# A change to a kernel

A Trainium2 kernel in raw Bass. Each change is traced through the code before it is run; then its result is given, and at the end why.

## The inputs

From the reference program:

~~~python
D_MODEL = 1024
BATCH = 1
SEQ = 256
DEPTH = 1
CHUNK = 64
Q_BLOCK = 128
DSA_HEADS = 8
DSA_HEAD_DIM = D_MODEL // DSA_HEADS
IDX_HEADS = 8
IDX_DIM = 64
IDX_TOPK_MAX = 256
GLA_HEADS = 4
GLA_DK = D_MODEL // 2 // GLA_HEADS
GLA_DV = D_MODEL // GLA_HEADS
GATE_RANK = 16
GATE_TAU = 16.0
N_EXPERTS = 32
TOP_K = 4
D_FF = D_MODEL
SWIGLU_LIMIT = 7.0
SWIGLU_ALPHA = 1.702
EXPERT_BLOCK = 128
EPS = 1e-6
IN_SIZES = (DSA_HEADS * DSA_HEAD_DIM, DSA_HEADS * DSA_HEAD_DIM, DSA_HEADS * DSA_HEAD_DIM,
            IDX_HEADS * IDX_DIM, IDX_DIM, IDX_HEADS,
            GLA_HEADS * GLA_DK, GLA_HEADS * GLA_DK, GLA_HEADS * GLA_DV, GLA_HEADS * GLA_DV,
            GATE_RANK, D_MODEL, D_MODEL)
IN_WIDTH = sum(IN_SIZES)
kernel_name = 'hybrid_dsa_gla_moe_adaln_block'
_drawn_inputs = setup_inputs
def setup_inputs(seed: int = 0) -> dict:
    key = jax.random.key(seed)
    ks = jax.random.split(key, 24)
    D = D_MODEL
    def nrm(k, shape, scale):
        return jax.random.normal(k, shape, jnp.float32) * scale
    return {
        'x': nrm(ks[0], (BATCH, SEQ, D), 1.0),
        'c': nrm(ks[1], (BATCH, D), 1.0),
        'w_ada': nrm(ks[2], (DEPTH, D, 6 * D), D ** -0.5),
        'b_ada': nrm(ks[3], (DEPTH, 6 * D), 0.02),
        'norm1_g': 1.0 + nrm(ks[4], (DEPTH, D), 0.02),
        'w_in': nrm(ks[5], (DEPTH, D, IN_WIDTH), D ** -0.5),
        'w_gate_lr': nrm(ks[6], (DEPTH, GATE_RANK, GLA_HEADS * GLA_DK), GATE_RANK ** -0.5),
        'b_gate': nrm(ks[7], (DEPTH, GLA_HEADS * GLA_DK), 0.1),
        'gla_norm_g': 1.0 + nrm(ks[8], (DEPTH, GLA_DV), 0.02),
        'w_branch_a': nrm(ks[9], (DEPTH, DSA_HEADS * DSA_HEAD_DIM, D), (DSA_HEADS * DSA_HEAD_DIM) ** -0.5),
        'w_branch_b': nrm(ks[10], (DEPTH, GLA_HEADS * GLA_DV, D), (GLA_HEADS * GLA_DV) ** -0.5),
        'w_out': nrm(ks[11], (DEPTH, D, D), D ** -0.5),
        'norm2_g': 1.0 + nrm(ks[12], (DEPTH, D), 0.02),
        'router_w': nrm(ks[13], (DEPTH, D, N_EXPERTS), D ** -0.5),
        'router_b': nrm(ks[14], (DEPTH, N_EXPERTS), 0.01),
        'w_gate_up': nrm(ks[15], (DEPTH, N_EXPERTS, D, 2 * D_FF), D ** -0.5),
        'b_gate_up': nrm(ks[16], (DEPTH, N_EXPERTS, 2 * D_FF), 0.02),
        'w_down': nrm(ks[17], (DEPTH, N_EXPERTS, D_FF, D), D_FF ** -0.5),
        'b_down': nrm(ks[18], (DEPTH, N_EXPERTS, D), 0.02),
        'final_g': 1.0 + nrm(ks[19], (D,), 0.02),
    }
def setup_inputs(seed=0):
    import zlib
    import numpy as np
    out = dict(_drawn_inputs(seed))
    spreads = {}
    factors = {'gla_norm_g': 3.889,
     'b_gate_up': 6.732,
     'b_down': 8.0,
     'final_g': 7.897,
     'router_b': 3.764}
    for name, (base, spread) in spreads.items():
        noise = np.random.default_rng([zlib.crc32(name.encode()), seed]).standard_normal(out[name].shape)
        drawn = base * np.exp(spread * noise) if base else spread * noise
        out[name] = __import__('jax').numpy.asarray(drawn.astype(out[name].dtype))
    for name, factor in factors.items():
        out[name] = (out[name] * factor).astype(out[name].dtype)
    return out
~~~

## The kernel

This version passes the check below. Parts that the changes do not touch are left out, as marked.

~~~python
from contextlib import ExitStack
import concourse.bass as bass
from concourse import mybir
F32 = mybir.dt.float32
I32 = mybir.dt.int32
BF16 = mybir.dt.bfloat16
ALU = mybir.AluOpType
ACT = mybir.ActivationFunctionType
AX = mybir.AxisListType
ds = bass.ds
P = 128
CHUNK = 64
EPS = 1e-6
IDX_DIM = 64
GATE_TAU = 16.0
TOP_K = 4
LIMIT = 7.0
ALPHA = 1.702
HIDDEN = -1.0e30
GONE = -3.0e38
PAD = -2.0e38
SLOTS = 64
PLAN = (
# ... lines 24 to 42 left out
NUMBER = {name: n for n, (name, _) in enumerate(PLAN)}
TAKER = dict(PLAN)
TAKEN = [t for t in PLAN[:10] if t[0][:2] != "xT"] + [t for t in PLAN[:10] if t[0][:2] == "xT"] + PLAN[10:]
OUT_COUNT = {name: 1 + sum(1 for _, w in TAKEN[:n] if w == who) for n, (name, who) in enumerate(TAKEN)}
PIECES = (
# ... lines 48 to 55 left out
PIECE_NO = {(kind, c): n for n, (kind, c, _) in enumerate(PIECES)}
def hybrid_block(nc, x, c, w_ada, b_ada, norm1_g, w_in, w_gate_lr, b_gate, gla_norm_g, w_branch_a, w_branch_b, w_out,
                 norm2_g, router_w, router_b, w_gate_up, b_gate_up, w_down, b_down, final_g, out):
    _, T, D = x.shape
    TT, KT = T // P, D // P
    H = D // P
    IH = 8
    GH = 4
    DV = D // GH
    NCH = T // CHUNK
    RANK = w_gate_lr.shape[1]
    E = w_gate_up.shape[1]
    MAXB = E + T * TOP_K // SLOTS
# ... lines 69 to 75 left out
    def columns(w, a, n):
        return w[0, :, a:a + n].rearrange("(k p) n -> p k n", p=P)
    def piece_source(kind, i):
        w = {"ada": w_ada, "wa": w_branch_a, "wb": w_branch_b, "wo": w_out}.get(kind, w_in)
        return columns(w, col.get(kind, 0) + 512 * i, 512)
    with ExitStack() as ctx:
        KB = 1024
        base = 16512
        def sb(name, at_kb, shape, dt=F32):
            return nc.alloc_sbuf_tensor_at(name, shape, dt, offset=base + int(at_kb * KB))
        def sem(name):
            return ctx.enter_context(nc.semaphore(name))
        piece = [sb(f"piece{i}", 16 * i, [P, KT, 512]) for i in range(NP2)]
        gu_slot = [sb(f"gu_slot{j}", 8 * j, [P, 2048]) for j in range(8)]
# ... lines 90 to 93 left out
        G = sb("G", 72, [P, GH * T])
# ... lines 95 to 98 left out
        S = [None, sb("S1", 72, [P, GH * DV]), sb("S2", 84, [P, GH * DV]), sb("S3", 92, [P, GH * DV])]
# ... lines 100 to 103 left out
        AT = sb("AT", 96, [P, 512])
        qiT = sb("qiT", 98, [P, IH // 2, T])
        kiT = sb("kiT", 102, [P, T])
        xs = sb("xs", 104, [P, TT, D])
# ... lines 108 to 133 left out
        gt2 = sb("gt2", 180, [P, D])
# ... lines 135 to 141 left out
        ident = sb("ident", 194, [P, P])
        ones = sb("ones", 194.5, [P, P])
        inv32 = sb("inv32", 195, [P, P])
        stack = sb("stack", 197.0, [P, 32])
        before = sb("before", 195.5, [P, P])
# ... lines 147 to 151 left out
        def small(name, shape, dt=F32):
            n = 1
            for s in shape[1:]:
                n *= s
            t = sb(name, m_at[0], shape, dt)
            m_at[0] += (n * 4 + 31) // 32 * 32 / KB
            assert base + m_at[0] * KB <= 229368
            return t
# ... lines 160 to 174 left out
        sq = small("sq", [P, 8])
        sqe = small("sqe", [P, 8])
        root = small("root", [P, 8])
        rs = small("rs", [P, 8])
        rt_a = small("rt_a", [P, 8])
        rt_b = small("rt_b", [P, 8])
        lg = sb("lg", 152, [P, TT, E + TOP_K])
        lgw = sb("lgw", 152.5, [P, TT, E + TOP_K])
        r8 = sb("r8", 153, [P, TT, 8])
        nr8 = sb("nr8", 153.25, [P, TT])
        chosen = sb("chosen", 153.5, [P, TT, E])
        eexp = sb("eexp", 153.75, [P, TT, E])
        wts = sb("wts", 154, [P, TT, E])
        slot_id = sb("slot_id", 154.25, [P, TT, E])
        blocks = sb("blocks", 154.5, [P, E])
        blk_t = sb("blk_t", 154.75, [P, E])
        cum = sb("cum", 155, [P, E])
        cumx = sb("cumx", 155.25, [P, E])
        le = sb("le", 155.5, [MAXB + 1, E])
        eofc = sb("eofc", 155.75, [MAXB + 1, 1])
        eofw = sb("eofw", 159, [MAXB + 1, 3 * E])
        steps8 = sb("steps8", 156, [P, T // SLOTS])
        over = sb("over", 156.25, [P, E, T // SLOTS])
        rpart = sb("rpart", 158, [P, T])
        eof = small("eof", [1, MAXB + 1])
        need_w = small("need_w", [1, MAXB + 1])
        table_e = small("table_e", [1, MAXB + 1], I32)
        table_w = small("table_w", [1, MAXB + 1], I32)
        table_used = small("table_used", [1, E], I32)
        table_n = small("table_n", [1, 1], I32)
        number = small("number", [P, 1])
        expert_no = small("expert_no", [3 * E, 1])
        of_block = small("of_block", [3 * E, MAXB + 1])
        primer = small("primer", [P, 14])
        usedf = small("usedf", [1, E])
        iota = small("iota", [P, SLOTS])
        warm = small("warm", [P, 2])
        acc = sb("acc", 120, [P, TT, D])
        xg = sb("xg", 128, [P, 4, P])
        gx = sb("gx", 130, [P, 512])
        gcl = sb("gcl", 132, [P, 512])
        sig = sb("sig", 134, [P, 512])
        ucl = sb("ucl", 136, [P, 512])
        act_t = sb("act_t", 138, [P, 512])
        actT = sb("actT", 140, [P, 4, P])
        ysb = sb("ysb", 142, [P, 512])
        sel = sb("sel", 144, [P, TT, SLOTS])
        selw = sb("selw", 144.5, [P, TT, 2, SLOTS])
        selwT = sb("selwT", 145.5, [P, T])
        wT = sb("wT", 147, [E, T])
        esel = sb("esel", 148, [3 * E, SLOTS], BF16)
        final = sb("final", 0, [P, TT, D])
        junk2 = sb("junk2", 160, [P, D])
        bank = [ctx.enter_context(nc.psum_tensor(f"bank{i}", [P, 512], F32)) for i in range(8)]
        sum_bank = [[bank[6], bank[7]], [bank[4], bank[5]]]
        tile_full = sem("tile_full")
        out_act = sem("out_act")
        out_dve = sem("out_dve")
        piece_in = [sem(f"piece_in{i}") for i in range(NP2)]
        x_in, c_in, g1_in, bcol_in, wsm_in, wgl_in, misc_in, late_in = (
# ... lines 235 to 248 left out
        eofc_ready = sem("eofc_ready")
        rneg_ready, rexp_ready, chosen_ready, wts_ready, tables_ready = (
            sem(n) for n in ("rneg_ready", "rexp_ready", "chosen_ready", "wts_ready", "tables_ready"))
        gu_in = [sem(f"gu_in{j}") for j in range(8)]
        dn_in = [sem(f"dn_in{j}") for j in range(4)]
        bgu_in, bd_in = sem("bgu_in"), sem("bd_in")
        gu_used = [sem(f"gu_used{j}") for j in range(8)]
        dn_used = [sem(f"dn_used{j}") for j in range(3)]
        bias3_ready = sem("bias3_ready")
        sel_ready, gath_full, gx_out, gxT_full, xg_out = (
            sem(n) for n in ("sel_ready", "gath_full", "gx_out", "gxT_full", "xg_out"))
        selw_ready, selwT_full, selw_out = sem("selw_ready"), sem("selwT_full"), sem("selw_out")
        gu_full, gcl_ready, ucl_ready, sig_ready, gs_ready, act_ready = (
            sem(n) for n in ("gu_full", "gcl_ready", "ucl_ready", "sig_ready", "gs_ready", "act_ready"))
        actT_full, actT_out, y_full, y_out, sc_full, acc_out = (
            sem(n) for n in ("actT_full", "actT_out", "y_full", "y_out", "sc_full", "acc_out"))
        numbers_ready = sem("numbers_ready")
        iota_ready, add_done = sem("iota_ready"), sem("add_done")
        fss_ready, fvar_ready, froot_ready, fin_ready, stored = (
            sem(n) for n in ("fss_ready", "fvar_ready", "froot_ready", "fin_ready", "stored"))
        def tile(name):
            return bank[NUMBER[name] % 8]
        def wait_tile(eng, name):
            eng.wait_ge(tile_full, NUMBER[name] + 1)
        def wait_out(eng, name):
            eng.wait_ge(out_act if TAKER[name] == "A" else out_dve, OUT_COUNT[name])
        class Steps:
            def __init__(self, eng, own):
                self.eng, self.own, self.count, self.last = eng, own, {}, None
            def __call__(self, ins, signal=None):
                signal = signal or self.own
                ins.then_inc(signal, 1)
                self.count[signal.name] = self.count.get(signal.name, 0) + 1
                self.last = (signal, self.count[signal.name])
            def settle(self):
                self.eng.wait_ge(*self.last)
        block = ctx.enter_context(nc.Block())
        @block.sync
        def _(sp):
            def load_expert_piece(e, j):
                if j < 8:
                    sp.dma_start(gu_slot[j][:], w_gate_up[0, e, j * P:(j + 1) * P, :] if isinstance(e, int) else
                                 w_gate_up[0, ds(e, 1), j * P:(j + 1) * P, :].rearrange("a p n -> p (a n)")).then_inc(gu_in[j], 16)
                else:
                    i = j - 8
                    rows = slice(2 * i * P, 2 * (i + 1) * P)
                    sp.dma_start(dn_slot[i][:], w_down[0, e, rows, :].rearrange("(i p) n -> p i n", p=P) if isinstance(e, int) else
                                 w_down[0, ds(e, 1), rows, :].rearrange("a (i p) n -> p (a i) n", p=P)).then_inc(dn_in[i], 16)
            for n, (kind, i, last) in enumerate(PIECES):
                if n >= NP2:
                    wait_tile(sp, PIECES[n - NP2][2])
                sp.dma_start(piece[n % NP2][:], piece_source(kind, i)).then_inc(piece_in[n % NP2], 16)
                if kind in ("wa", "wb"):
                    wait_tile(sp, "o3")
                    load_expert_piece(0, 8 + 2 * (kind == "wb") + i)
            for j in range(8):
                user = [last for n, (_, _, last) in enumerate(PIECES) if n % NP2 == j // 2][-1]
                wait_tile(sp, user)
                load_expert_piece(0, j)
            sp.wait_ge(tables_ready, 1)
            with sp.Fori(1, E) as e:
                free = sp.value_load(table_used[0:1, ds(e, 1)], min_val=1, max_val=MAXB + 1)
                for j in range(12):
                    here, used = (gu_in[j], gu_used[j]) if j < 8 else (dn_in[j - 8], (dn_used + [y_full])[j - 8])
                    sp.wait_ge(here, 16 * e)
                    sp.wait_ge(used, free)
                    load_expert_piece(e, j)
            sp.wait_ge(fin_ready, TT)
            sp.dma_start(out[0].rearrange("(t p) n -> p t n", p=P), final[:]).then_inc(stored, 16)
            sp.wait_ge(stored, 16)
        @block.gpsimd
        def _(pool):
            step = Steps(pool, pool_step)
            step(nc.gpsimd.memset(ident[:], 0.0))
            step(nc.gpsimd.memset(ones[:], 1.0))
            step(nc.gpsimd.memset(inv32[:], 1.0 / 32))
            step(nc.gpsimd.memset(stack[:], 0.0))
            step(nc.gpsimd.iota(iota[:], [[1, SLOTS]], base=0, channel_multiplier=0, allow_small_or_imprecise_dtypes=True))
            step.settle()
            step(nc.gpsimd.affine_select(out=ident[:], in_=ident[:], compare_op=ALU.not_equal, fill=1.0, base=0,
                                         pattern=[[-1, P]], channel_multiplier=1))
            for q in range(4):
                v = stack[32 * q:32 * q + 32, :]
                step.settle()
                step(nc.gpsimd.affine_select(out=v, in_=v, compare_op=ALU.not_equal, fill=1.0, base=0,
                                             pattern=[[-1, 32]], channel_multiplier=1))
            step.settle()
            step(nc.gpsimd.affine_select(out=before[:], in_=ones[:], compare_op=ALU.is_gt, fill=0.0, base=0,
                                         pattern=[[1, P]], channel_multiplier=-1))
            step(nc.gpsimd.memset(reset[:], 1.0))
            step.settle()
            step(nc.gpsimd.memset(reset[:].rearrange("p (c i) -> p c i", i=CHUNK)[:, :, 0:1], 0.0), consts_ready)
            wait_out(pool, "AT")
            for half in range(2):
                v = AT[64 * half:64 * half + 64, :].rearrange("p (c i) -> p c i", i=CHUNK)
                step(nc.gpsimd.affine_select(out=v, in_=v, compare_op=ALU.is_ge, fill=0.0, base=0,
                                             pattern=[[0, 2 * GH], [1, CHUNK]], channel_multiplier=-1), at_masked)
            wait_tile(pool, "ya3")
            pool.dma_start(sc2g[:], norm2_g[0:1, :].to_broadcast([P, D])).then_inc(g2_in, 16)
            for part, dst in ((2, gt1), (3, sh2), (5, gt2), (4, fgb)):
                pool.dma_start(dst[:], b_ada[0:1, part * D:(part + 1) * D].to_broadcast([P, D])).then_inc(brow_in, 16)
            wait_tile(pool, "yT3")
            for i in range(3):
                pool.dma_start(bgu[E * i:E * (i + 1), :], b_gate_up[0]).then_inc(bgu_in, 16)
            pool.dma_start(bd[:], b_down[0]).then_inc(bd_in, 16)
            wait_out(pool, "ab5")
            pool.dma_start(fgb[:], final_g.rearrange("(a n) -> a n", a=1).to_broadcast([P, D])).then_inc(fg_in, 16)
            wait_tile(pool, "wa3")
            step(nc.gpsimd.iota(steps8[:], [[SLOTS, T // SLOTS]], base=0, channel_multiplier=0,
                                allow_small_or_imprecise_dtypes=True))
            for i in range(3):
                step(nc.gpsimd.iota(expert_no[E * i:E * (i + 1), :], [[0, 1]], base=0, channel_multiplier=1,
                                    allow_small_or_imprecise_dtypes=True))
                step.settle()
            step(nc.gpsimd.iota(number[:], [[0, 1]], base=0, channel_multiplier=1,
                                allow_small_or_imprecise_dtypes=True), numbers_ready)
        @block.scalar
        def _(act):
            step = Steps(act, act_step)
            A = nc.scalar.activation
            act.dma_start(ccol[:], c[0].rearrange("(k p) -> p k", p=P), allow_slow_non_contiguous=True).then_inc(c_in, 16)
            act.dma_start(xs[:], x[0].rearrange("(t p) n -> p t n", p=P)).then_inc(x_in, 16)
            act.dma_start(bcol[:], b_ada[0, 0:2 * D].rearrange("(k p) -> p k", p=P), allow_slow_non_contiguous=True).then_inc(bcol_in, 16)
            act.dma_start(g1[:], norm1_g[0].rearrange("(k p) -> p k", p=P), allow_slow_non_contiguous=True).then_inc(g1_in, 16)
# ... lines 373 to 401 left out
            take("small", (kiT[0:64, :], tile("small")[0:64, 0:T], ACT.Copy, {}),
                 (kiT[64:P, :], tile("small")[0:64, 0:T], ACT.Copy, {}),
                 (wiT[:], tile("small")[64:64 + IH, 0:T], ACT.Copy, dict(scale=float(IH) ** -0.5)),
                 (lrT[:], tile("small")[96:96 + RANK, 0:T], ACT.Copy, {}))
# ... lines 406 to 418 left out
            step(A(softp[:], softp[:], ACT.Ln, bias=1.0), softp_ready)
            def take_qk(dst, kind, i):
                take(f"{kind}{i}", (dst[:, 2 * i:2 * i + 2, :].rearrange("p a b -> p (a b)"), tile(f"{kind}{i}")[:], ACT.Copy, {}))
            def take_rows(dst, kind, i):
                cc, t = divmod(i, TT)
                take(f"{kind}{i}", (dst[:, t, 512 * cc:512 * cc + 512], tile(f"{kind}{i}")[:], ACT.Copy, {}))
# ... lines 425 to 450 left out
            def exps(g):
                n, w = (4, P) if g < 2 else (2, 2 * P)
                act.wait_ge(nmx_ready, g + 1)
                for j in range(n):
                    ins = A(prob[g % 4][:, j * w:(j + 1) * w], prob[g % 4][:, j * w:(j + 1) * w], ACT.Exp,
                            bias=nmx[:, 4 * g + j:4 * g + j + 1], accum_out=esum[:, 4 * g + j:4 * g + j + 1])
                    step(ins, exp_ready if j == n - 1 else None)
            def gate_sig(i):
                cc, t = divmod(i, TT)
                wait_tile(act, f"gb{i}")
                step(A(yb[:, t, 512 * cc:512 * cc + 512], tile(f"gb{i}")[:], ACT.Sigmoid), gsig_ready)
            def take_probT(g):
                if g >= 4:
                    wait_tile(act, f"ya{g - 4}")
                take(f"pt{g}", (probT[g % 4][:], tile(f"pt{g}")[:], ACT.Copy, {}))
            def take_ya(i):
                t, half = divmod(i, 2)
                take(f"ya{i}", (yaT[:, 4 * half:4 * half + 4, t * P:(t + 1) * P],
                                tile(f"ya{i}")[:].rearrange("p (h q) -> p h q", h=4), ACT.Copy, {}))
# ... lines 470 to 494 left out
            take_ya(3)
            def take_sig(dst, kind, i):
                take(f"{kind}{i}", (dst[:, 2 * i:2 * i + 2, :].rearrange("p a b -> p (a b)"), tile(f"{kind}{i}")[:], ACT.Sigmoid, {}))
            def take_T(dst, kind, i):
                t, half = divmod(i, 2)
                take(f"{kind}{i}", (dst[:, 4 * half:4 * half + 4, t * P:(t + 1) * P],
                                    tile(f"{kind}{i}")[:].rearrange("p (h q) -> p h q", h=4), ACT.Copy, {}))
            def take_part(r):
                if r >= 2:
                    wait_tile(act, f"ab{r - 2}")
                take(f"ap{r}", (modq[r % 2][:], tile(f"ap{r}")[:], ACT.Copy, {}))
# ... lines 506 to 532 left out
            take("rp", (rpart[:], tile("rp")[:, 0:T], ACT.Copy, {}))
# ... lines 534 to 540 left out
            step(A(xg[:].rearrange("p j s -> p (j s)"), bank[3][:], ACT.Copy), xg_out)
            act.wait_ge(tables_ready, 1)
            nb = act.value_load(table_n[0:1, 0:1], min_val=1, max_val=MAXB)
            with act.Fori(0, nb) as g:
                g1_ = act.snap(g + 1)
                g2_ = act.snap(g + 2)
                act.wait_ge(gcl_ready, g1_)
                A(sig[:], gcl[:], ACT.Sigmoid, scale=ALPHA).then_inc(sig_ready, 1)
                act.wait_ge(gath_full, g2_)
                A(gx[:], bank[2][:], ACT.Copy).then_inc(gx_out, 1)
                act.wait_ge(gxT_full, g2_)
                A(xg[:].rearrange("p j s -> p (j s)"), bank[3][:], ACT.Copy).then_inc(xg_out, 1)
                act.wait_ge(actT_full, g1_)
                A(actT[:].rearrange("p c s -> p (c s)"), bank[4][:], ACT.Copy).then_inc(actT_out, 1)
                act.wait_ge(selwT_full, g1_)
                A(selwT[:], bank[1][:, 0:T], ACT.Copy).then_inc(selw_out, 1)
                act.wait_ge(y_full, g2_)
                A(ysb[:], bank[5][:], ACT.Copy).then_inc(y_out, 1)
            act.wait_ge(add_done, 1)
            for t in range(TT):
                step(A(junk2[:], xs[:, t, :], ACT.Square, accum_out=sq[:, t:t + 1]), fss_ready)
                step.settle()
            act.wait_ge(fvar_ready, 1)
            step(A(root[:, 0:TT], sqe[:, 0:TT], ACT.Sqrt), froot_ready)
        @block.vector
        def _(dve):
            V = nc.vector
            step = Steps(dve, dve_step)
            def chain(ins, signal=None):
                step(ins, signal)
                step.settle()
            def inverse_root(n, count, seen, var_ready, root_ready):
                dve.wait_ge(*seen)
                chain(V.tensor_scalar(sqe[:, 0:n], sq[:, 0:n], 1.0 / count, EPS, ALU.mult, ALU.add), var_ready)
                dve.wait_ge(root_ready, 1)
                chain(V.reciprocal(rt_a[:, 0:n], root[:, 0:n]))
                chain(V.tensor_tensor(rt_b[:, 0:n], rt_a[:, 0:n], rt_a[:, 0:n], ALU.mult))
                chain(V.tensor_tensor(rt_b[:, 0:n], rt_b[:, 0:n], sqe[:, 0:n], ALU.mult))
                chain(V.tensor_scalar(rt_b[:, 0:n], rt_b[:, 0:n], -0.5, 1.5, ALU.mult, ALU.add))
                chain(V.tensor_tensor(rs[:, 0:n], rt_a[:, 0:n], rt_b[:, 0:n], ALU.mult))
# ... lines 581 to 668 left out
            def logits(g):
# ... lines 670 to 673 left out
                if g >= 4:
                    wait_tile(dve, f"pt{g - 4}")
                wait_tile(dve, f"lg{g}")
                L = prob[g % 4][:].rearrange("p (h s) -> p h s", h=n)
                chain(V.scalar_tensor_tensor(L, tile(f"lg{g}")[:].rearrange("p (h s) -> p h s", h=n), float(P) ** -0.5,
# ... lines 679 to 681 left out
            def normalize(g):
                n, w = (4, P) if g < 2 else (2, T)
                dve.wait_ge(exp_ready, g + 1)
                chain(V.reciprocal(erec[:, 4 * g:4 * g + n], esum[:, 4 * g:4 * g + n]))
                for j in range(n):
                    step(V.tensor_scalar(prob[g % 4][:, j * w:(j + 1) * w], prob[g % 4][:, j * w:(j + 1) * w],
                                         erec[:, 4 * g + j:4 * g + j + 1], None, ALU.mult), prob_ready if j == n - 1 else None)
# ... lines 689 to 732 left out
            def take_wa(i):
                wait_tile(dve, f"wa{i}")
                wait_out(dve, f"ga{i}")
                step(V.tensor_tensor(mergedT[:, 2 * i:2 * i + 2, :].rearrange("p a b -> p (a b)"), tile(f"wa{i}")[:],
                                     gaT[:, 2 * i:2 * i + 2, :].rearrange("p a b -> p (a b)"), ALU.mult), out_dve)
            def take_wb(i):
                m = mergedT[:, 2 * i:2 * i + 2, :].rearrange("p a b -> p (a b)")
                wait_tile(dve, f"wb{i}")
                chain(V.tensor_tensor(tmp[:], tile(f"wb{i}")[:], gmT[:, 2 * i:2 * i + 2, :].rearrange("p a b -> p (a b)"),
                                      ALU.mult), out_dve)
                chain(V.tensor_tensor(m, m, tmp[:], ALU.add), merged_ready)
            def take_wo(i):
                cc, t = divmod(i, TT)
                xv = xs[:, t, 512 * cc:512 * cc + 512]
                wait_tile(dve, f"wo{i}")
                chain(V.tensor_tensor(tmp[:], tile(f"wo{i}")[:], gt1[:, 512 * cc:512 * cc + 512], ALU.mult), out_dve)
                chain(V.tensor_tensor(xv, xv, tmp[:], ALU.add), x2_ready)
# ... lines 750 to 812 left out
            for t in range(TT):
                chain(V.scalar_tensor_tensor(slot_id[:, t, :], cumx[:], float(SLOTS), tile("rt")[:, t * E:(t + 1) * E],
                                             ALU.mult, ALU.add), out_dve if t == 1 else None)
                chain(V.scalar_tensor_tensor(slot_id[:, t, :], slot_id[:, t, :], 1.0, chosen[:, t, :], ALU.add, ALU.mult))
                chain(V.tensor_scalar(slot_id[:, t, :], slot_id[:, t, :], -1.0, None, ALU.add))
            wait_tile(dve, "te")
            step(V.tensor_scalar(of_block[:], tile("te")[0:3 * E, 0:MAXB + 1], expert_no[:], None, ALU.is_equal))
            chain(V.tensor_scalar(eof[:], tile("te")[0:1, 0:MAXB + 1], float(E - 1), None, ALU.min), out_dve)
            step(V.tensor_copy(table_e[:], eof[:]))
            step(V.tensor_scalar(need_w[:], eof[:], 16.0, 16.0, ALU.mult, ALU.add))
            chain(V.tensor_scalar(usedf[:], cumx[0:1, :], 1.0, None, ALU.add))
            step(V.tensor_copy(table_w[:], need_w[:]))
            step(V.tensor_copy(table_used[:], usedf[:]))
            chain(V.tensor_copy(table_n[:], cum[0:1, E - 1:E]), tables_ready)
            def select(e):
                for t in range(TT):
                    ins = V.tensor_scalar(sel[:, t, :], iota[:], slot_id[:, t, ds(e, 1)], None, ALU.is_equal)
                ins.then_inc(sel_ready, 1)
            def select_weights(e, g):
                V.tensor_scalar(esel[:], ones[0:3 * E, 0:SLOTS], of_block[:, g], None, ALU.mult)
                for t in range(TT):
                    ins = V.tensor_scalar(selw[:, t, :, :], iota[:].unsqueeze(1).to_broadcast([P, 2, SLOTS]),
                                          slot_id[:, t, ds(e, 1)], wts[:, t, ds(e, 1)], ALU.is_equal, ALU.mult)
                ins.then_inc(selw_ready, 1)
            e0 = dve.value_load(table_e[0:1, 0:1], min_val=0, max_val=E - 1)
            select(e0)
            select_weights(e0, slice(0, 1))
            for n, s_ in enumerate(gu_used + dn_used + [y_full]):
                step(V.memset(primer[:, n:n + 1], 0.0), s_)
            for i in range(4):
                t, half = divmod(i, 2)
                wait_tile(dve, f"bs{i}")
                step(V.tensor_copy(acc[:, t, 512 * half:512 * half + 512], tile(f"bs{i}")[:]), out_dve)
            step(V.memset(primer[:, 13:14], 0.0), acc_out)
            step(V.memset(ysb[:], 0.0), y_out)
            step(V.memset(selwT[:], 0.0), selw_out)
            def add_rows():
                for t in range(TT):
                    for q in range(2):
                        dst = acc[:, t, 512 * q:512 * q + 512]
                        ins = V.tensor_tensor(dst, dst, sum_bank[t][q][:], ALU.add)
                ins.then_inc(acc_out, 1)
            nb = dve.value_load(table_n[0:1, 0:1], min_val=1, max_val=MAXB)
            with dve.Fori(0, nb) as g:
                g1_ = dve.snap(g + 1)
                e = dve.value_load(table_e[0:1, ds(g + 1, 1)], min_val=0, max_val=E - 1)
                dve.wait_ge(gath_full, g1_)
                dve.wait_ge(selw_ready, g1_)
                V.tensor_scalar(iota[:], iota[:], float(SLOTS), None, ALU.add).then_inc(iota_ready, 1)
                dve.wait_ge(iota_ready, g1_)
                select(e)
                dve.wait_ge(sc_full, g1_)
                dve.wait_ge(acc_out, g1_)
                add_rows()
                dve.wait_ge(gu_full, g1_)
                V.tensor_scalar(gcl[:], bank[0][:], LIMIT, None, ALU.min).then_inc(gcl_ready, 1)
                V.tensor_scalar(ucl[:], bank[1][:], LIMIT, -LIMIT, ALU.min, ALU.max).then_inc(ucl_ready, 1)
                dve.wait_ge(sig_ready, g1_)
                V.tensor_tensor(gcl[:], gcl[:], sig[:], ALU.mult).then_inc(gs_ready, 1)
                dve.wait_ge(gs_ready, g1_)
                V.scalar_tensor_tensor(act_t[:], ucl[:], 1.0, gcl[:], ALU.add, ALU.mult).then_inc(act_ready, 1)
                dve.wait_ge(selwT_full, g1_)
                select_weights(e, ds(g + 1, 1))
            dve.wait_ge(sc_full, dve.snap(nb + 1))
            add_rows()
            dve.wait_ge(acc_out, dve.snap(nb + 2))
            for t in range(TT):
                chain(V.tensor_tensor(acc[:, t, :], acc[:, t, :], gt2[:], ALU.mult))
                chain(V.tensor_tensor(xs[:, t, :], xs[:, t, :], acc[:, t, :], ALU.add), add_done if t == 1 else None)
            inverse_root(TT, D, (fss_ready, TT), fvar_ready, froot_ready)
            dve.wait_ge(fg_in, 16)
            for j in range(4):
                dve.wait_ge(gu_in[j], 16 * E)
            for t in range(TT):
                step(V.scalar_tensor_tensor(final[:, t, :], xs[:, t, :], rs[:, t:t + 1], fgb[:], ALU.mult, ALU.mult), fin_ready)
        @block.tensor
        def _(pe):
            M = nc.tensor.matmul
            filled = [0]
            def begin(name):
                assert PLAN[filled[0]][0] == name, (PLAN[filled[0]][0], name)
                if filled[0] >= 8:
                    wait_out(pe, PLAN[filled[0] - 8][0])
                filled[0] += 1
                return tile(name)
            def full(ins):
                ins.then_inc(tile_full, 1)
            def arrived(kind, c):
                n = PIECE_NO[kind, c]
                pe.wait_ge(piece_in[n % NP2], 16 * (n // NP2 + 1))
                return piece[n % NP2]
# ... lines 904 to 928 left out
            def transposes(name, src, t, half):
                ps = begin(name)
                for j in range(4):
                    a = (4 * half + j) * P
                    ins = nc.tensor.transpose(ps[:, j * P:(j + 1) * P], src[:, t, a:a + P], ident[:])
                full(ins)
            pe.wait_ge(consts_ready, 1)
            pe.wait_ge(silc_ready, 1)
            def modulation_columns(ps, a, i):
                wait_out(pe, f"ada{i}")
                for f in range(4):
                    ins = M(ps[:, a + f:a + f + 1], modp[i][:, f * P:(f + 1) * P], inv32[:, 0:1], start=True, stop=True)
                return ins
# ... lines 942 to 1039 left out
            def prob_transposes(g):
                ps = begin(f"pt{g}")
                pe.wait_ge(prob_ready, g + 1)
                for j in range(4):
                    ins = nc.tensor.transpose(ps[:, j * P:(j + 1) * P], prob[g % 4][:, j * P:(j + 1) * P], ident[:])
                full(ins)
# ... lines 1046 to 1096 left out
            def add_parts(r):
                ps = begin(f"ab{r}")
                wait_out(pe, f"ap{r}")
                full(M(ps[:], inv32[:], modq[r % 2][:], start=True, stop=True))
# ... lines 1101 to 1132 left out
            ps = begin("rl")
            wait_out(pe, "rp")
            for t in range(TT):
                M(ps[:, t * E:(t + 1) * E], rpart[:, t * P:(t + 1) * P], stack[:], start=True, stop=False)
# ... lines 1137 to 1155 left out
            def bias_sums(i):
                t, half = divmod(i, 2)
                full(M(begin(f"bs{i}")[:], wT[:, t * P:(t + 1) * P], bd[:, 512 * half:512 * half + 512], start=True, stop=True))
            bias_sums(0)
            def gather(also=None):
                for t in range(TT):
                    for q in range(2):
                        ins = M(bank[2][64 * q:64 * q + 64, :], sel[:, t, :], h2[:, t, 512 * q:512 * q + 512],
                                start=(t == 0), stop=(t == TT - 1))
                        if also is not None and t == 0 and q == 0:
                            ins.then_inc(also, 1)
                ins.then_inc(gath_full, 1)
            def gather_transposes():
                for j in range(4):
                    ins = nc.tensor.transpose(bank[3][:, j * P:(j + 1) * P], gx[:, j * P:(j + 1) * P], ident[:])
                ins.then_inc(gxT_full, 1)
            def scatter():
                for t in range(TT):
                    for q in range(2):
                        ins = M(sum_bank[t][q][:], selwT[64 * q:64 * q + 64, t * P:(t + 1) * P], ysb[64 * q:64 * q + 64, :],
                                start=True, stop=True)
                ins.then_inc(sc_full, 1)
            wait_out(pe, "te")
            pe.wait_ge(sel_ready, 1)
            gather()
            bias_sums(1)
            pe.wait_ge(gx_out, 1)
            gather_transposes()
            bias_sums(2)
            bias_sums(3)
            pe.wait_ge(tables_ready, 1)
            pe.wait_ge(bias3_ready, 1)
            nb = pe.value_load(table_n[0:1, 0:1], min_val=1, max_val=MAXB)
            with pe.Fori(0, nb) as g:
                g1_ = pe.snap(g + 1)
                g2_ = pe.snap(g + 2)
                landed = pe.value_load(table_w[0:1, ds(g, 1)], min_val=16, max_val=16 * E)
                pe.wait_ge(xg_out, g1_)
                pe.wait_ge(selw_ready, g1_)
                pe.wait_ge(selw_out, g1_)
                for k in range(KT):
                    pe.wait_ge(gu_in[k], landed)
                    for u in range(2):
                        for q in range(2):
                            cols_ = slice(1024 * u + 512 * q, 1024 * u + 512 * q + 512)
                            ins = M(bank[u][64 * q:64 * q + 64, :], xg[:, k % 4, 64 * (k // 4):64 * (k // 4) + 64],
                                    gu_slot[k][:, cols_], start=(k == 0), stop=(k == KT - 1))
                    ins.then_inc(gu_used[k] if k < KT - 1 else gu_full, 1)
                    if k == 0:
                        for u in range(2):
                            for q in range(2):
                                cols_ = slice(1024 * u + 512 * q, 1024 * u + 512 * q + 512)
                                M(bank[u][64 * q:64 * q + 64, :], esel[:], bias3[:, cols_], start=False, stop=False)
                        pe.wait_ge(y_out, g1_)
                        scatter()
                pe.wait_ge(sel_ready, g2_)
                gather(gu_used[KT - 1])
                pe.wait_ge(gx_out, g2_)
                gather_transposes()
                pe.wait_ge(acc_out, g2_)
                pe.wait_ge(act_ready, g1_)
                for j in range(4):
                    ins = nc.tensor.transpose(bank[4][:, j * P:(j + 1) * P], act_t[:, j * P:(j + 1) * P], ident[:])
# ... lines 1219 to 1221 left out
                ins.then_inc(selwT_full, 1)
                pe.wait_ge(actT_out, g1_)
                for f in range(KT):
                    if f % 2 == 0:
                        pe.wait_ge(dn_in[f // 2], landed)
                    for q in range(2):
                        ins = M(bank[5][64 * q:64 * q + 64, :], actT[:, f % 4, 64 * (f // 4):64 * (f // 4) + 64],
                                dn_slot[f // 2][:, f % 2, 512 * q:512 * q + 512], start=(f == 0), stop=(f == KT - 1))
                    if f % 2 == 1:
                        ins.then_inc(dn_used[f // 2] if f < KT - 1 else y_full, 1)
            pe.wait_ge(selw_out, pe.snap(nb + 1))
            pe.wait_ge(y_out, pe.snap(nb + 1))
            scatter()
_INS = ['x', 'c', 'w_ada', 'b_ada', 'norm1_g', 'w_in', 'w_gate_lr', 'b_gate', 'gla_norm_g', 'w_branch_a', 'w_branch_b',
        'w_out', 'norm2_g', 'router_w', 'router_b', 'w_gate_up', 'b_gate_up', 'w_down', 'b_down', 'final_g']
def kernel(**inputs):
    import numpy as np
    import concourse.bacc as bacc
    from concourse.bass_utils import run_bass_kernel_spmd
    nc = bacc.Bacc("TRN2", target_bir_lowering=False, num_devices=1)
    arrays, args = {}, []
    for name in _INS:
        a = np.ascontiguousarray(inputs[name])
        arrays[f"in_{name}"] = a
        args.append(nc.dram_tensor(f"in_{name}", a.shape, mybir.dt.from_np(a.dtype), kind="ExternalInput").ap())
    out = nc.dram_tensor("out_0", inputs['x'].shape, F32, kind="ExternalOutput").ap()
    hybrid_block(nc, *args, out)
    r = run_bass_kernel_spmd(nc, [arrays], core_ids=[0])
    return r.results[0]["out_0"]
~~~

## The check

Each version is built for the chip and then run in the instruction-level simulator with its race detector on. The run must end, and the outputs must be finite and agree with the reference within bounds. A version can fail by a data race, a semaphore race, a deadlock, NaN or inf, wrong values, a read of memory that it has not written, or a refusal by the build. The simulator fills memory that was never written with NaN and refuses most reads of bytes that still belong to an earlier tile. The race detector takes semaphore waits and drains, with what follows from them, as order. Queue order serves between TensorE's matmuls and transposes, except in the row-tile case below; on another engine it does not order a compute instruction's write after an earlier compute instruction's read, whatever the distance. It also counts as data races, when nothing orders them, two engines on one PSUM bank and 32-partition quadrant, reads included; two matmuls from different row tiles of one tiling mode into one bank and quadrant; and two Pool instructions in which different Q7 cores both read or both write the same 16 partitions, the cores being counted from each operand's start partition. A wait on an engine's compute instruction covers its earlier compute instructions. Most reads of SBUF or PSUM bytes last written under another tensor's name are refused, padding included.

## Change 1, to the kernel above

~~~diff
--- before.py
+++ after.py
@@ -178,28 +178,30 @@
         rs = small("rs", [P, 8])
         rt_a = small("rt_a", [P, 8])
         rt_b = small("rt_b", [P, 8])
-        lg = sb("lg", 152, [P, TT, E + TOP_K])
-        lgw = sb("lgw", 152.5, [P, TT, E + TOP_K])
-        r8 = sb("r8", 153, [P, TT, 8])
-        nr8 = sb("nr8", 153.25, [P, TT])
-        chosen = sb("chosen", 153.5, [P, TT, E])
-        eexp = sb("eexp", 153.75, [P, TT, E])
-        wts = sb("wts", 154, [P, TT, E])
-        slot_id = sb("slot_id", 154.25, [P, TT, E])
-        blocks = sb("blocks", 154.5, [P, E])
-        blk_t = sb("blk_t", 154.75, [P, E])
-        cum = sb("cum", 155, [P, E])
-        cumx = sb("cumx", 155.25, [P, E])
-        le = sb("le", 155.5, [MAXB + 1, E])
-        eofc = sb("eofc", 155.75, [MAXB + 1, 1])
-        eofw = sb("eofw", 159, [MAXB + 1, 3 * E])
-        steps8 = sb("steps8", 156, [P, T // SLOTS])
-        over = sb("over", 156.25, [P, E, T // SLOTS])
-        rpart = sb("rpart", 158, [P, T])
+        lg = sb("lg", 184, [P, TT, E + TOP_K])
+        lgw = sb("lgw", 184.5, [P, TT, E + TOP_K])
+        r8 = sb("r8", 185, [P, TT, 8])
+        nr8 = sb("nr8", 185.25, [P, TT])
+        chosen = sb("chosen", 185.5, [P, TT, E])
+        eexp = sb("eexp", 185.75, [P, TT, E])
+        wts = sb("wts", 186, [P, TT, E])
+        slot_id = sb("slot_id", 186.25, [P, TT, E])
+        blocks = sb("blocks", 186.5, [P, E])
+        blk_t = sb("blk_t", 186.75, [P, E])
+        cum = sb("cum", 187, [P, E])
+        cumx = sb("cumx", 187.25, [P, E])
+        le = sb("le", 187.5, [MAXB + 1, E])
+        eofc = sb("eofc", 187.75, [MAXB + 1, 1])
+        eofw = sb("eofw", 177, [MAXB + 1, 3 * E])
+        steps8 = small("steps8", [P, T // SLOTS])
+        over = sb("over", 188.25, [P, E, T // SLOTS])
+        rpart = sb("rpart", 176, [P, T])
         eof = small("eof", [1, MAXB + 1])
         need_w = small("need_w", [1, MAXB + 1])
         table_e = small("table_e", [1, MAXB + 1], I32)
         table_w = small("table_w", [1, MAXB + 1], I32)
+        table_s = small("table_s", [1, MAXB + 1], I32)
+        need_s = small("need_s", [1, MAXB + 1])
         table_used = small("table_used", [1, E], I32)
         table_n = small("table_n", [1, 1], I32)
         number = small("number", [P, 1])
@@ -208,8 +210,11 @@
         primer = small("primer", [P, 14])
         usedf = small("usedf", [1, E])
         iota = small("iota", [P, SLOTS])
+        copied = small("copied", [P, 4])
+        waited = small("waited", [P, 4])
         warm = small("warm", [P, 2])
-        acc = sb("acc", 120, [P, TT, D])
+        stage = [sb(f"stage{j}", a, [P, 2048]) for j, a in enumerate((120, 152, 160, 168))]
+        rowt = sb("rowt", 176, [P, TT, 512])
         xg = sb("xg", 128, [P, 4, P])
         gx = sb("gx", 130, [P, 512])
         gcl = sb("gcl", 132, [P, 512])
@@ -224,7 +229,7 @@
         wT = sb("wT", 147, [E, T])
         esel = sb("esel", 148, [3 * E, SLOTS], BF16)
         final = sb("final", 0, [P, TT, D])
-        junk2 = sb("junk2", 160, [P, D])
+        junk2 = sb("junk2", 132, [P, D])
         bank = [ctx.enter_context(nc.psum_tensor(f"bank{i}", [P, 512], F32)) for i in range(8)]
         sum_bank = [[bank[6], bank[7]], [bank[4], bank[5]]]
         tile_full = sem("tile_full")
@@ -255,6 +260,9 @@
         gu_used = [sem(f"gu_used{j}") for j in range(8)]
         dn_used = [sem(f"dn_used{j}") for j in range(3)]
         bias3_ready = sem("bias3_ready")
+        stage_in = [sem(f"stage_in{j}") for j in range(4)]
+        staged = [sem(f"staged{j}") for j in range(4)]
+        row_scaled, row_added = [sem(f"row_scaled{q}") for q in range(2)], sem("row_added")
         sel_ready, gath_full, gx_out, gxT_full, xg_out = (
             sem(n) for n in ("sel_ready", "gath_full", "gx_out", "gxT_full", "xg_out"))
         selw_ready, selwT_full, selw_out = sem("selw_ready"), sem("selwT_full"), sem("selw_out")
@@ -263,7 +271,7 @@
         actT_full, actT_out, y_full, y_out, sc_full, acc_out = (
             sem(n) for n in ("actT_full", "actT_out", "y_full", "y_out", "sc_full", "acc_out"))
         numbers_ready = sem("numbers_ready")
-        iota_ready, add_done = sem("iota_ready"), sem("add_done")
+        iota_ready, add_done, last_full = sem("iota_ready"), sem("add_done"), sem("last_full")
         fss_ready, fvar_ready, froot_ready, fin_ready, stored = (
             sem(n) for n in ("fss_ready", "fvar_ready", "froot_ready", "fin_ready", "stored"))
         def tile(name):
@@ -285,6 +293,9 @@
         block = ctx.enter_context(nc.Block())
         @block.sync
         def _(sp):
+            def load_stage(e, j):
+                sp.dma_start(stage[j][:], w_gate_up[0, e, j * P:(j + 1) * P, :] if isinstance(e, int) else
+                             w_gate_up[0, ds(e, 1), j * P:(j + 1) * P, :].rearrange("a p n -> p (a n)")).then_inc(stage_in[j], 16)
             def load_expert_piece(e, j):
                 if j < 8:
                     sp.dma_start(gu_slot[j][:], w_gate_up[0, e, j * P:(j + 1) * P, :] if isinstance(e, int) else
@@ -305,17 +316,28 @@
                 user = [last for n, (_, _, last) in enumerate(PIECES) if n % NP2 == j // 2][-1]
                 wait_tile(sp, user)
                 load_expert_piece(0, j)
+            wait_tile(sp, "rp")
+            for j in range(4):
+                load_stage(1, j)
             sp.wait_ge(tables_ready, 1)
-            with sp.Fori(1, E) as e:
+            def load_rest(e):
                 free = sp.value_load(table_used[0:1, ds(e, 1)], min_val=1, max_val=MAXB + 1)
-                for j in range(12):
+                for j in range(4, 12):
                     here, used = (gu_in[j], gu_used[j]) if j < 8 else (dn_in[j - 8], (dn_used + [y_full])[j - 8])
                     sp.wait_ge(here, 16 * e)
                     sp.wait_ge(used, free)
                     load_expert_piece(e, j)
-            sp.wait_ge(fin_ready, TT)
-            sp.dma_start(out[0].rearrange("(t p) n -> p t n", p=P), final[:]).then_inc(stored, 16)
-            sp.wait_ge(stored, 16)
+            with sp.Fori(1, E - 1) as e:
+                load_rest(e)
+                next_ = sp.snap(e + 1)
+                for j in range(4):
+                    sp.wait_ge(staged[j], next_)
+                    load_stage(next_, j)
+            load_rest(E - 1)
+            for t in range(TT):
+                sp.wait_ge(fin_ready, t + 1)
+                sp.dma_start(out[0, t * P:(t + 1) * P, :], final[:, t, :]).then_inc(stored, 16)
+            sp.wait_ge(stored, 16 * TT)
         @block.gpsimd
         def _(pool):
             step = Steps(pool, pool_step)
@@ -353,7 +375,6 @@
             pool.dma_start(bd[:], b_down[0]).then_inc(bd_in, 16)
             wait_out(pool, "ab5")
             pool.dma_start(fgb[:], final_g.rearrange("(a n) -> a n", a=1).to_broadcast([P, D])).then_inc(fg_in, 16)
-            wait_tile(pool, "wa3")
             step(nc.gpsimd.iota(steps8[:], [[SLOTS, T // SLOTS]], base=0, channel_multiplier=0,
                                 allow_small_or_imprecise_dtypes=True))
             for i in range(3):
@@ -362,6 +383,17 @@
                 step.settle()
             step(nc.gpsimd.iota(number[:], [[0, 1]], base=0, channel_multiplier=1,
                                 allow_small_or_imprecise_dtypes=True), numbers_ready)
+            for j in range(4):
+                pool.wait_ge(gu_in[j], 16)
+                step(nc.gpsimd.memset(copied[:, j:j + 1], 0.0), staged[j])
+            pool.wait_ge(tables_ready, 1)
+            with pool.Fori(1, E) as e:
+                free = pool.value_load(table_used[0:1, ds(e, 1)], min_val=1, max_val=MAXB + 1)
+                for j in range(4):
+                    pool.wait_ge(stage_in[j], 16 * e)
+                    pool.wait_ge(gu_used[j], free)
+                    nc.gpsimd.tensor_tensor(waited[:, j:j + 1], ones[:, 0:1], ones[:, 0:1], ALU.mult)
+                    nc.gpsimd.tensor_copy(gu_slot[j][:], stage[j][:]).then_inc(staged[j], 1)
         @block.scalar
         def _(act):
             step = Steps(act, act_step)
@@ -556,8 +588,9 @@
                 A(selwT[:], bank[1][:, 0:T], ACT.Copy).then_inc(selw_out, 1)
                 act.wait_ge(y_full, g2_)
                 A(ysb[:], bank[5][:], ACT.Copy).then_inc(y_out, 1)
-            act.wait_ge(add_done, 1)
-            for t in range(TT):
+            step(A(warm[:, 0:1], ident[:, 0:1], ACT.Sqrt))
+            for t in range(TT):
+                act.wait_ge(add_done, t + 1)
                 step(A(junk2[:], xs[:, t, :], ACT.Square, accum_out=sq[:, t:t + 1]), fss_ready)
                 step.settle()
             act.wait_ge(fvar_ready, 1)
@@ -822,6 +855,8 @@
             step(V.tensor_scalar(need_w[:], eof[:], 16.0, 16.0, ALU.mult, ALU.add))
             chain(V.tensor_scalar(usedf[:], cumx[0:1, :], 1.0, None, ALU.add))
             step(V.tensor_copy(table_w[:], need_w[:]))
+            chain(V.tensor_scalar(need_s[:], eof[:], 1.0, None, ALU.add))
+            step(V.tensor_copy(table_s[:], need_s[:]))
             step(V.tensor_copy(table_used[:], usedf[:]))
             chain(V.tensor_copy(table_n[:], cum[0:1, E - 1:E]), tables_ready)
             def select(e):
@@ -839,19 +874,27 @@
             select_weights(e0, slice(0, 1))
             for n, s_ in enumerate(gu_used + dn_used + [y_full]):
                 step(V.memset(primer[:, n:n + 1], 0.0), s_)
-            for i in range(4):
-                t, half = divmod(i, 2)
-                wait_tile(dve, f"bs{i}")
-                step(V.tensor_copy(acc[:, t, 512 * half:512 * half + 512], tile(f"bs{i}")[:]), out_dve)
-            step(V.memset(primer[:, 13:14], 0.0), acc_out)
             step(V.memset(ysb[:], 0.0), y_out)
             step(V.memset(selwT[:], 0.0), selw_out)
-            def add_rows():
-                for t in range(TT):
-                    for q in range(2):
-                        dst = acc[:, t, 512 * q:512 * q + 512]
-                        ins = V.tensor_tensor(dst, dst, sum_bank[t][q][:], ALU.add)
-                ins.then_inc(acc_out, 1)
+            for i in range(4):
+                t, half = divmod(i, 2)
+                cols_ = slice(512 * half, 512 * half + 512)
+                wait_tile(dve, f"bs{i}")
+                chain(V.tensor_tensor(rowt[:, i % 2, :], tile(f"bs{i}")[:], gt2[:, cols_], ALU.mult), out_dve)
+                chain(V.tensor_tensor(xs[:, t, cols_], xs[:, t, cols_], rowt[:, i % 2, :], ALU.add))
+            step(V.memset(primer[:, 13:14], 0.0), acc_out)
+            def add_rows(g1_):
+                dve.wait_ge(sc_full, g1_)
+                for q in range(2):
+                    cols_ = slice(512 * q, 512 * q + 512)
+                    dve.wait_ge(row_added if q else acc_out, g1_)
+                    for t in range(TT):
+                        ins = V.tensor_tensor(rowt[:, t, :], sum_bank[t][q][:], gt2[:, cols_], ALU.mult)
+                    ins.then_inc(row_scaled[q], 1)
+                    dve.wait_ge(row_scaled[q], g1_)
+                    for t in range(TT):
+                        ins = V.tensor_tensor(xs[:, t, cols_], xs[:, t, cols_], rowt[:, t, :], ALU.add)
+                    ins.then_inc(acc_out if q else row_added, 1)
             nb = dve.value_load(table_n[0:1, 0:1], min_val=1, max_val=MAXB)
             with dve.Fori(0, nb) as g:
                 g1_ = dve.snap(g + 1)
@@ -861,9 +904,7 @@
                 V.tensor_scalar(iota[:], iota[:], float(SLOTS), None, ALU.add).then_inc(iota_ready, 1)
                 dve.wait_ge(iota_ready, g1_)
                 select(e)
-                dve.wait_ge(sc_full, g1_)
-                dve.wait_ge(acc_out, g1_)
-                add_rows()
+                add_rows(g1_)
                 dve.wait_ge(gu_full, g1_)
                 V.tensor_scalar(gcl[:], bank[0][:], LIMIT, None, ALU.min).then_inc(gcl_ready, 1)
                 V.tensor_scalar(ucl[:], bank[1][:], LIMIT, -LIMIT, ALU.min, ALU.max).then_inc(ucl_ready, 1)
@@ -873,16 +914,16 @@
                 V.scalar_tensor_tensor(act_t[:], ucl[:], 1.0, gcl[:], ALU.add, ALU.mult).then_inc(act_ready, 1)
                 dve.wait_ge(selwT_full, g1_)
                 select_weights(e, ds(g + 1, 1))
-            dve.wait_ge(sc_full, dve.snap(nb + 1))
-            add_rows()
-            dve.wait_ge(acc_out, dve.snap(nb + 2))
-            for t in range(TT):
-                chain(V.tensor_tensor(acc[:, t, :], acc[:, t, :], gt2[:], ALU.mult))
-                chain(V.tensor_tensor(xs[:, t, :], xs[:, t, :], acc[:, t, :], ALU.add), add_done if t == 1 else None)
+            dve.wait_ge(acc_out, dve.snap(nb + 1))
+            for t in range(TT):
+                dve.wait_ge(last_full, t + 1)
+                for q in range(2):
+                    ins = V.tensor_tensor(rowt[:, q, :], sum_bank[t][q][:], gt2[:, 512 * q:512 * q + 512], ALU.mult)
+                chain(ins)
+                chain(V.tensor_tensor(xs[:, t, :], xs[:, t, :], rowt[:].rearrange("p q n -> p (q n)"), ALU.add), add_done)
             inverse_root(TT, D, (fss_ready, TT), fvar_ready, froot_ready)
             dve.wait_ge(fg_in, 16)
-            for j in range(4):
-                dve.wait_ge(gu_in[j], 16 * E)
+            dve.wait_ge(staged[0], E)
             for t in range(TT):
                 step(V.scalar_tensor_tensor(final[:, t, :], xs[:, t, :], rs[:, t:t + 1], fgb[:], ALU.mult, ALU.mult), fin_ready)
         @block.tensor
@@ -1169,12 +1210,18 @@
                 for j in range(4):
                     ins = nc.tensor.transpose(bank[3][:, j * P:(j + 1) * P], gx[:, j * P:(j + 1) * P], ident[:])
                 ins.then_inc(gxT_full, 1)
-            def scatter():
+            def scatter(each=None):
                 for t in range(TT):
                     for q in range(2):
                         ins = M(sum_bank[t][q][:], selwT[64 * q:64 * q + 64, t * P:(t + 1) * P], ysb[64 * q:64 * q + 64, :],
                                 start=True, stop=True)
-                ins.then_inc(sc_full, 1)
+                    if each is not None:
+                        ins.then_inc(each, 1)
+                if each is None:
+                    ins.then_inc(sc_full, 1)
+            pe.wait_ge(bias3_ready, 1)
+            pe.wait_ge(tables_ready, 1)
+            nb = pe.value_load(table_n[0:1, 0:1], min_val=1, max_val=MAXB)
             wait_out(pe, "te")
             pe.wait_ge(sel_ready, 1)
             gather()
@@ -1183,18 +1230,19 @@
             gather_transposes()
             bias_sums(2)
             bias_sums(3)
-            pe.wait_ge(tables_ready, 1)
-            pe.wait_ge(bias3_ready, 1)
-            nb = pe.value_load(table_n[0:1, 0:1], min_val=1, max_val=MAXB)
             with pe.Fori(0, nb) as g:
                 g1_ = pe.snap(g + 1)
                 g2_ = pe.snap(g + 2)
                 landed = pe.value_load(table_w[0:1, ds(g, 1)], min_val=16, max_val=16 * E)
+                copies = pe.value_load(table_s[0:1, ds(g, 1)], min_val=1, max_val=E)
                 pe.wait_ge(xg_out, g1_)
                 pe.wait_ge(selw_ready, g1_)
                 pe.wait_ge(selw_out, g1_)
                 for k in range(KT):
-                    pe.wait_ge(gu_in[k], landed)
+                    if k < 4:
+                        pe.wait_ge(staged[k], copies)
+                    else:
+                        pe.wait_ge(gu_in[k], landed)
                     for u in range(2):
                         for q in range(2):
                             cols_ = slice(1024 * u + 512 * q, 1024 * u + 512 * q + 512)
@@ -1231,7 +1279,7 @@
                         ins.then_inc(dn_used[f // 2] if f < KT - 1 else y_full, 1)
             pe.wait_ge(selw_out, pe.snap(nb + 1))
             pe.wait_ge(y_out, pe.snap(nb + 1))
-            scatter()
+            scatter(last_full)
 _INS = ['x', 'c', 'w_ada', 'b_ada', 'norm1_g', 'w_in', 'w_gate_lr', 'b_gate', 'gla_norm_g', 'w_branch_a', 'w_branch_b',
         'w_out', 'norm2_g', 'router_w', 'router_b', 'w_gate_up', 'b_gate_up', 'w_down', 'b_down', 'final_g']
 def kernel(**inputs):
~~~

### Trace

1. Hunks in order.
- Allocation: `lg` through `over` go from 152 KB to 184 KB; `eofw` to 177, `rpart` to 176, `steps8` to `small`; `table_s` and `need_s` are new.
- `copied`, `waited`, `stage` (120, 152, 160, 168) and `rowt` (176) are new; `acc` goes; `junk2` moves to 132.
- Semaphores `stage_in`, `staged`, `row_scaled`, `row_added` and `last_full` are added.
- SP: `load_stage`, `load_rest`, and the output stored per row tile.
- Pool: the `wa3` wait is dropped; a loop copies `stage[j]` to `gu_slot[j]`, j < 4.
- ACT: early `Sqrt`, and a wait on `add_done` per t.
- DVE: `table_s`; the `y_out` and `selw_out` memsets move ahead of the `bs` tiles; bs sums and `add_rows` go through `rowt` into `xs`; new tail.
- PE: `scatter(each)`, earlier waits on `bias3_ready` and `tables_ready`, and `staged[k]` for k < 4.

2. Stage counts. SP loads `load_stage(1, j)`, so `stage_in[j]` is 16. Pool's memset after `pool.wait_ge(gu_in[j], 16)` makes `staged[j]` 1 for expert 0. At e=1 Pool waits for 16 and copies, giving `staged` 2; SP waits `staged[j] >= next_` = 2 and loads expert 2, giving 32. At e=15: `stage_in` 240, `staged` 16, and SP then loads expert 16. SP's loop ends at e=30 with expert 31 loaded; `load_rest(E - 1)` follows. Pool's last trip, e=31, waits for 496 and makes `staged` 32. PE's `copies` is `eof + 1`: 1 for expert 0, 32 for expert 31. The counts agree, with one stage DMA per slot in flight.

3. Could Pool overwrite a slot PE still reads? `pool.wait_ge(gu_used[j], free)` has `free` = `cumx[e] + 1`, which is the primer plus the blocks of earlier experts. `gu_used[k]` rises on the last matmul over that slot. Could SP and Pool wait on each other? SP holds the load of expert e+1 for the copy of e; that copy needs only stage e, already requested, and PE's earlier blocks. No cycle there.

4. Pool operands: `tensor_copy` and `tensor_tensor` are SBUF to SBUF, which Pool may do; all start at partition 0, so cores match. `waited` is never read. Its rewrite at e=2 follows a `stage_in` value that SP could only cause after `staged` from e=1, so it is ordered. `ones` was written by Pool and settled.

5. Memory. `rowt` spans 176 to 180 KB, over `rpart` (1 KB) and `eofw` (384 bytes). The first write to `rowt` follows `wait_tile(dve, "bs0")`; PE had then finished `rl`, which reads `rpart`, and `te`, which comes earlier on PE. `rowt` is written before each read. The former tenants of 152–176 and 184–189 are declared in omitted lines, so nothing is claimed of them. `small` grows by 32+224+224+32+32 = 544 bytes; its total cannot be formed.

6. `add_rows`, g=0. The wait is `sc_full >= 1`, then `acc_out >= 1` from `primer[:, 13:14]`. Two products go to `rowt`, then `row_scaled[0]` is awaited, two adds follow, `row_added` is 1. For q=1 that wait guards the overwrite of `rowt`; the last add makes `acc_out` 2. At trip g the values are g+1 on entry and g+2 on exit. Each multiply has one PSUM input and one SBUF input. The loop body closes within DVE.

7. What did the moved memsets order for PE? In the old code DVE ran: wait `bs0`..`bs3`, copy each tile to `acc`, then memset `ysb` with `y_out`. PE's `pe.wait_ge(y_out, g1_)` at g=0 therefore also covered DVE's reads of the four bs tiles, since a wait on an engine's compute instruction covers its earlier compute instructions. Now `step(V.memset(ysb[:], 0.0), y_out)` and the `selwT` memset precede the `for i in range(4)` loop. Value 1 of `y_out` no longer says anything about those reads.

8. Does any other PE wait cover them? PE after `bias_sums(3)`, at g=0: `xg_out >= 1` comes from ACT after `gxT_full`; `selw_ready >= 1` comes from `select_weights(e0, ...)`, ahead of the bs loop; `selw_out >= 1` from the moved memset. `staged[k] >= copies` comes from Pool and `gu_in[k]` from SP. Then `y_out >= 1`, then `scatter()`. The `acc_out` wait, `pe.wait_ge(acc_out, g2_)`, stands after the scatter, before the bank 4 transposes. `sel_ready` for g2_ also comes later. `begin` only waits for the tile eight places back, and no `begin` follows bs3. None of them covers the reads.

9. Which banks? `tile(name)` is `bank[NUMBER[name] % 8]`; the `PLAN` body is omitted, so the bs numbers are not printed. At g=0 PE writes banks 0 and 1 at k=0 and then banks 6, 7, 4, 5 in `scatter()`, all before `acc_out`. Only banks 2 and 3 escape, and four bs tiles in consecutive plan places take four different banks. Whatever the start, at least two fall in banks PE overwrites. The interleaving with `gather()` in bank 2 and transposes in bank 3 points to banks 4–7, exactly the scatter targets.

10. Followed through: after bs3 fills, DVE must run `V.tensor_tensor(rowt[:, i % 2, :], tile(f"bs{i}")[:], gt2[:, cols_], ALU.mult)` and settled adds. PE meanwhile may pass all its waits and issue writes into the same bank and all quadrants. The Trainium skill's PSUM page says a TensorE write and a VectorE access on one bank and quadrant must be semaphore-guarded, with no arbitration by hardware. Here no semaphore joins them.

11. Remaining places. PE's earlier `tables_ready` needs only `te`, already issued. `bias3_ready` is produced in omitted lines, so its order against the gather cannot be judged. Tail: DVE waits `acc_out >= nb+1`, then `last_full` per t; `chain` guards `rowt` reuse. `junk2` over `gcl` and `sig` is written after `add_done`, behind DVE's last reads. `final` lies over `gu_slot[0]`, guarded by `staged[0] >= E` (1 + 31 = 32). The two stores end at `stored` 32.

12. Weighing: the staging protocol and `rowt` ordering hold. The first fault expected is the g=0 PE write to PSUM banks whose bs contents DVE has no ordered read of, since `y_out` moved ahead of those reads. The missing order exists on every schedule, so the detector should report it as a data race; wrong sums would be a secondary effect. The forecast is a data race.

Verdict before the run: it fails with a data race (chance of passing: 9 in 100).

### Result

The version failed with a data race.

~~~text
PsumBankConflict: PSUM bank conflict (core 0): DVE READ(bank6) and the earlier PE WRITE(bank6) both use PSUM bank 6, partitions 0-31, and nothing orders them: the earlier instruction is PE instruction #975 and engine DVE is only synchronized with PE instructions through #965.
Prior Instruction I-2811 :  PE Matmult wait:S[y_out]>=R[PE_tmp_2796] out=[dt.float32@bank6_set:[[512, 128], [1, 512]]] in=[dt.float32@ysb_211_set:[[512, 64], [1, 512]], dt.float32@selwT_214_set:[[256, 64], [1, 128]]] start_tensor_calc=True stop_tensor_calc=True tile_size=(64, 128) tile_position=(0, 0) 
Current Instruction I-1450 : DVE TensorTensor wait:S[tile_full]>=127 out=[dt.float32@rowt_203_set:[[1024, 128], [1, 512]]] in=[dt.float32@bank6_set:[[512, 128], [1, 512]], dt.float32@gt2_120_set:[[1024, 128], [1, 512]]] op=AluOpType.mult  update:S[out_dve]++1
~~~

## Trying a fix

Steps 7 to 10 found this fault. PE #975 is the `scatter()` matmul waiting on `y_out`; the DVE read of bank6, waiting for `tile_full` 127, is a bs product into `rowt`. DVE is synchronized only through #965. Both memsets must again follow all four bs reads.

~~~diff
--- before.py
+++ after.py
@@ -875,6 +875,4 @@
             for n, s_ in enumerate(gu_used + dn_used + [y_full]):
                 step(V.memset(primer[:, n:n + 1], 0.0), s_)
-            step(V.memset(ysb[:], 0.0), y_out)
-            step(V.memset(selwT[:], 0.0), selw_out)
             for i in range(4):
                 t, half = divmod(i, 2)
@@ -884,4 +882,6 @@
                 chain(V.tensor_tensor(xs[:, t, cols_], xs[:, t, cols_], rowt[:, i % 2, :], ALU.add))
             step(V.memset(primer[:, 13:14], 0.0), acc_out)
+            step(V.memset(ysb[:], 0.0), y_out)
+            step(V.memset(selwT[:], 0.0), selw_out)
             def add_rows(g1_):
                 dve.wait_ge(sc_full, g1_)
~~~

PE waits for `selw_out` before its first writes to banks 0 and 1, and for `y_out` before `scatter()`. Both now come after the settled bs reads, so every overwritten bank is covered. Semaphore counts and memory totals stay the same, and DVE needs nothing from the expert loop to finish the bs loop, so no deadlock arises. The remaining risk is a later fault, in the stage copies or the new tail, that this race hid. Chance of passing: 85 in 100.

The patched version passed the check.

The run confirms that moving both memsets back removes the race; the patched version was not run on a chip. The fault is cured, and only the early placing of the memsets is given up. "Both memsets must again follow all four bs reads" asks too much: PE also passes `selw_out` before `scatter()`, so that memset alone behind the reads would order them. The run does not prove the staging or tail hunks separately.

## Why change 1 failed

The deciding rule is in the check and on the Trainium skill's PSUM page: two engines on one bank and quadrant must be ordered by a semaphore. In the kernel before the change both memsets stood after the `tensor_copy` loop, so the first values of `y_out` and `selw_out` covered DVE's earlier PSUM reads.

A chip would be exposed too: the page says the hardware does not arbitrate, raises `PSUM_COLLISION` and returns wrong data. Also, `scatter()` with `start=True` would overwrite bias sums not yet read.

The trace in hindsight. The forecast of a data race was right. Steps 7 to 10 decided it. Step 9 left the bs bank numbers open because `PLAN` is omitted; the message settles one of them, within its guess of banks 4 to 7. Its count, at least two of four consecutive banks overwritten, needed no guess. Step 8 lists the `gu_in[k]` waits ahead of `y_out`, but `scatter()` runs at k = 0 and those waits come at k = 4 and later, so before the first scatter PE passes only `staged[0]` of that group; the finding that no other wait covers the reads stands. What step 5 left open about the former tenants, and step 11 about `bias3_ready`, stays unprinted, though the patched version passes with both unchanged.

To carry over. When a signalling instruction is moved earlier on its engine, list the earlier instructions its semaphore used to cover, PSUM reads above all, and look for another wait that orders the other engine's next conflicting access to the same memory, which for PSUM is any access to the same bank and quadrant.
